# A change to a kernel

A Trainium2 kernel in raw Bass. Each change is traced through the code before it is run; then its result is given, and at the end why.

## The inputs

From the reference program:

~~~python
D_MODEL = 1024
BATCH = 1
SEQ = 128
DEPTH = 2
DEC_BATCH = 1
DEC_SEQ = 128
PAST_LEN = 128
GRID_W = 64
N_BRANCH = 4
BR_W = D_MODEL // N_BRANCH
MLA_HEADS = 4
MLA_NOPE = 64
MLA_ROPE = 32
MLA_QK = MLA_NOPE + MLA_ROPE
MLA_V = BR_W // MLA_HEADS
MLA_Q_LORA = 256
MLA_KV_LORA = 128
SC_W = BR_W
SC_K = 3
NA_HEADS = 4
NA_HD = BR_W // NA_HEADS
NA_W = NA_HEADS * NA_HD
NA_WIN_R = 8
NA_WIN_C = 16
CF_W = BR_W
CF_K = 31
D_FF = 3584
N_EXPERTS = 8
TOP_K = 2
D_FF_E = 3584
N_DENSE = (DEPTH + 1) // 2
N_MOE = DEPTH // 2
ROPE_THETA = 10000.0
EPS = 1e-6
Q_BLOCK = 128
DENSE_SWEEP_KEYS = 2048
_S1 = MLA_Q_LORA
_S2 = _S1 + MLA_KV_LORA + MLA_ROPE
_S3 = _S2 + 3 * SC_W
_S4 = _S3 + 3 * NA_W
_S5 = _S4 + 2 * CF_W
IN_COLS = _S5 + N_BRANCH * D_MODEL
IN_SPLITS = (_S1, _S2, _S3, _S4, _S5)
kernel_name = 'hybrid_diffusion_mla_natten_conv_step'
~~~

The reference program's inputs, by name, type and shape:

~~~text
x_prompt: float32 [1, 128, 1024]
x_sample: float32 [1, 128, 1024]
cache_mla_ckv: float32 [1, 2, 128, 128]
cache_mla_kpe: float32 [1, 2, 128, 32]
cache_na_k: float32 [1, 2, 128, 4, 64]
cache_na_v: float32 [1, 2, 128, 4, 64]
c: float32 [1, 1024]
c_ctx: float32 [1024]
w_ada: float32 [2, 1024, 6144]
b_ada: float32 [2, 6144]
g_norm1: float32 [2, 1024]
w_in: float32 [2, 1024, 6560]
g_qa: float32 [2, 256]
w_uq: float32 [2, 256, 384]
g_kva: float32 [2, 128]
w_ukv: float32 [2, 128, 512]
g_mla_q: float32 [2, 96]
g_mla_k: float32 [2, 96]
sc_w: float32 [2, 3, 256]
g_na_q: float32 [2, 64]
g_na_k: float32 [2, 64]
na_rpb: float32 [2, 4, 15, 31]
cf_w: float32 [2, 31, 256]
cf_b: float32 [2, 256]
cf_ln_g: float32 [2, 256]
cf_ln_b: float32 [2, 256]
w_br: float32 [2, 4, 256, 1024]
w_o: float32 [2, 1024, 1024]
g_norm2: float32 [2, 1024]
w_ff_gate: float32 [1, 1024, 3584]
w_ff_up: float32 [1, 1024, 3584]
w_ff_down: float32 [1, 3584, 1024]
w_router: float32 [1, 1024, 8]
w_e_gate: float32 [1, 8, 1024, 3584]
w_e_up: float32 [1, 8, 1024, 3584]
w_e_down: float32 [1, 8, 3584, 1024]
~~~

## The kernel

This version passes the check below. Parts that the changes do not touch are left out, as marked.

~~~python
import concourse.bass as bass
from concourse import mybir
from contextlib import ExitStack
F32 = mybir.dt.float32
F32R = mybir.dt.float32r
I32 = mybir.dt.int32
ALU = mybir.AluOpType
ACT = mybir.ActivationFunctionType
AX = mybir.AxisListType
P = 128
D = 1024
KT = D // P
# ... lines 13 to 25 left out
STRIP = 32
# ... lines 27 to 32 left out
TURNED_STRIPS = 3
# ... lines 34 to 40 left out
def strips_of(i):
    return ITEM_STRIPS[i] if isinstance(i, int) and i < NEXP else OVER_STRIPS
# ... lines 43 to 45 left out
def strips_before(i):
    return strips_of(i - 1) if isinstance(i, int) else TURNED_STRIPS
# ... lines 48 to 89 left out
def e_place(j, i):
    if isinstance(i, int) and i == 0:
        return j % FIRST_SLOTS
    return E_RING[(LOADS * (i - 1) + j if isinstance(i, int) else LOADS * (FIXED - 1) + j % LOOP_SLOTS) % E_SLOTS]
# ... lines 94 to 97 left out
    if q == STEPS - 1:
        return ("gate", "up")[r // 4], q, r % 4, None
    if q % 2 == 0:
        return ("up", "gate")[r // 4], q, r % 4, None
    return ("gate", "up")[r % 4 // 2], q, r % 2, r // 4
def split_end(kind, q):
# ... lines 104 to 109 stand in the diff
SCATTER_LAST = (B_TURN, B_GATE, B_Y, B_Y + 1)
E_SELECT = 2
MIXER = [("tok", 0, 2), ("na_qk", 0, 2), ("na_v", 0, 1), ("sc", 0, 2), ("sc", 1, 1), ("cf", 0, 2)] \
    + [("gates", c, 2) for c in range(8)] + [("branch", c, 2) for c in range(2)] + [("out", c, 2) for c in range(2)]
ADA_LEAD = (0, 2, 1, 3)
ADA_FIRST = len(ADA_LEAD)
ADA_MIX = {6: 4, 22: 5, 24: 6, 26: 7, 28: 8, 30: 9}
ADA_FF = {0: [(0, 10), (0, 11)]}
for _n, (_k, _c) in enumerate([("gate", 1), ("gate", 2), ("down", 0), ("gate", 3), ("down", 1), ("gate", 4),
# ... lines 119 to 129 left out
def plan_slots():
    slots = []
    for l in range(DEPTH):
# ... lines 133 to 138 left out
        if l == 0:
            for j, (kind, c) in enumerate(FFN):
# ... lines 141 to 149 left out
ADA_UNIT = []
MIX, FF = [[], []], []
for _s, (_kind, _l, _i, _n) in enumerate(SLOTS):
# ... lines 153 to 166 left out
def merged_at(h):
    first = 2 * (h - M_BR) - 2
    return range(max(first, 0), KT if h == M_O - 1 else first + 2)
# ... lines 170 to 172 left out
def build(nc, x_prompt, x_sample, cache_mla_ckv, cache_mla_kpe, cache_na_k, cache_na_v, c, c_ctx,
# ... lines 174 to 177 left out
    with ExitStack() as ctx:
        def sb(name, shape, dt=F32):
            return ctx.enter_context(nc.sbuf_tensor(name, shape, dt))
        def sem(name):
# ... lines 182 to 191 left out
        scaleT = sb("scaleT", [P, 2, KT, 2])
        small = sb("small", [P, 192])
        itab = sb("itab", [1, 2 + ITEMS], I32)
        minus_half = sb("minus_half", [P, 1])
        with ExitStack() as dense:
# ... lines 197 to 200 left out
            xT = dense.enter_context(nc.sbuf_tensor("xT", [P, KT, NT], F32))
# ... lines 202 to 210 left out
            cond32 = dense.enter_context(nc.sbuf_tensor("cond32", [P, KT, 32], F32))
# ... lines 212 to 220 left out
        xe_lo = sb("xe_lo", [P, KT, P], F32R)
        xe_hi = sb("xe_hi", [P, KT, P], F32R)
        ps = ctx.enter_context(nc.psum_tensor("ps", [P, 8, 512], F32))
# ... lines 224 to 228 left out
        sq = big[:, 0:2048].rearrange("p (k t) -> p k t", k=KT)
        hF = big[:, 2048:4096].rearrange("p (k t) -> p k t", k=KT)
# ... lines 231 to 258 left out
        xe = KTf[:, 0:KT * P].rearrange("p (k s) -> p k s", k=KT)
# ... lines 260 to 263 left out
        kpc = small[:, 128:160]
# ... lines 265 to 271 left out
        wr = qk[:, 0:64].rearrange("p (k e) -> p k e", k=KT)
# ... lines 273 to 281 left out
        earlier = QTf[:, 256:320].rearrange("p (e f) -> p e f", e=NEXP)
# ... lines 283 to 290 left out
        both = qk[:, 528:528 + 2 * VIRT].rearrange("p (t e) -> p t e", t=2)
# ... lines 292 to 294 left out
        before = big[:, 2048:2048 + 64 * LEVELS * LEVELS].rearrange("p (a e) -> p a e", a=8 * LEVELS)
# ... lines 296 to 302 left out
        raw_landed = [sem(f"raw_landed{i}") for i in range(RAW)]
        e_landed = [sem(f"e_landed{i}") for i in range(E_SLOTS)]
        (hi_piece, lo_piece, piece_used, consts_in, x_in, cond_in, vrow_in, small_in,
# ... lines 306 to 308 left out
         proj_read, pair_sum, merged_f, merged_hi, merged_lo, wo_read) = map(sem, (
# ... lines 310 to 313 left out
             "proj_read pair_sum merged_f merged_hi merged_lo wo_read").split())
        (stats_in, squared, qa_normed, na_ready, hank_in, bias_turned, bias_kept, latent_turned, latent_kept,
# ... lines 316 to 318 left out
         stored) = map(sem, (
             "stats_in squared qa_normed na_ready hank_in bias_turned bias_kept latent_turned latent_kept "
             "qkv_done qkv_kept qk_ready heads_turned heads_kept scores_done max_done exp_done "
             "probs_turned probs_kept o_done o_scaled o_turned o_hi o_lo b_ready b_hi b_lo cf_used "
             "conv_v conv_ready ln_sum ln_sq_done ln_sqsum ln_ms ln_sdone ln_z ln_th ln_o d_hi d_lo "
             "stored").split())
# ... lines 325 to 335 stand in the diff
            if kind == "ada":
                return (8, 512), cols(w_ada, l, 512 * i, 512)
            if kind == "tok":
                return (8, 416), cols(w_in, l, C_QA, 416)
            if kind == "na_qk":
                return (8, 512), cols(w_in, l, C_NA, 512)
# ... lines 342 to 399 left out
        def _(sp):
# ... lines 401 to 403 left out
            for s, (kind, l, i, n) in enumerate(SLOTS):
# ... lines 405 to 414 left out
            def given_back(j, i):
                kind, ch = E_LOADS[j]
                if isinstance(i, int) and i == 0 and kind != "down":
# ... lines 418 to 425 left out
            def item_loads(e, i):
                for j, (kind, ch) in enumerate(E_LOADS):
# ... lines 428 to 437 left out
                    if not isinstance(i, int):
# ... lines 439 to 448 left out
                    elif j == RAW + 2:
                        sp.wait_ge(stored, 64 * DEPTH)
                        sp.wait_ge(res_turned, 4)
# ... lines 452 to 462 left out
            for r in range(4):
                half = slice(512 * (r // 2), 512 * (r // 2) + 512)
                sp.wait_ge(out_ready, r + 1)
                sp.dma_start((y_prompt, y_sample)[r % 2][0, :, half], acc[:, r % 2, half]).then_inc(y_stored, 16)
            sp.wait_ge(y_stored, 64)
            sp.wait_ge(stored, 64 * DEPTH)
        @block.gpsimd
        def _(pool):
            pool.memset(cond32[:, :, :], 0.0).then_inc(setup, 1)
            pool.memset(ones[:, :], 1.0).then_inc(setup, 1)
            pool.memset(minus_half[:, :], -0.5).then_inc(setup, 1)
            pool.memset(scpad[:, :, :, :], 0.0).then_inc(setup, 1)
            pool.memset(cfpad[:, :, :, :], 0.0).then_inc(setup, 1)
            def load_vectors(l):
                for src, at, n in ((g_norm1[l], V_N1, 8), (g_norm2[l], V_N2, 8), (g_qa[l], V_QA, 2),
                                   (cf_b[l], V_CFB, 2), (cf_ln_g[l], V_LNG, 2), (cf_ln_b[l], V_LNB, 2)):
                    pool.dma_start(vrow[at:at + n, :], src.rearrange("(k p) -> k p", p=P)).then_inc(vrow_in, 16)
# ... lines 480 to 545 left out
        def _(act):
# ... lines 547 to 550 left out
            def hi(H, c_):
# ... lines 552 to 556 left out
                act.activation(h, part, ACT.Copy).then_inc(hi_piece, 1)
            act.wait_ge(cond_turned, 1)
            act.activation(small[:, 64:80], ps[:, 7, 0:16], ACT.Tanh, scale=0.5).then_inc(cond_th, 1)
            def keep_x():
                for b in range(4):
                    act.wait_ge(x_turned, b + 1)
                    act.activation(flat2(xT[:, 2 * b:2 * b + 2, :]), ps[:, b, :], ACT.Copy).then_inc(x_kept, 1)
# ... lines 564 to 573 left out
            def keep_vectors(m):
                dst, n = (badaT[:, m // 2, :], 48) if m % 2 else (vecT[:, m // 2, :], V_ROWS)
                act.wait_ge(v_turned, m + 1)
                act.activation(dst, ps[:, vector_bank(m), 0:n], ACT.Copy).then_inc(v_kept, 1)
            def keep_ada(a):
# ... lines 579 to 581 left out
                act.activation(ada_row(a), ps[:, ada_bank(a), :], ACT.Copy).then_inc(ada_kept, 1)
# ... lines 583 to 588 left out
            def keep_heads(u, d, first):
# ... lines 590 to 597 left out
                else:
                    act.activation(KTf[0:d, 1024:1536], ps[0:d, 4, :], ACT.Copy).then_inc(heads_kept, 1)
            def exps(u, scale):
                act.wait_ge(max_done, u + 1)
                for s in range(3):
                    for h in range(HEADS):
# ... lines 604 to 606 left out
                        act.activation(Pr[:, s, h, :], src, ACT.Exp, bias=small[:, 60 + b:61 + b], scale=scale,
                                       accum_out=small[:, 76 + b:77 + b]).then_inc(exp_done, 1)
# ... lines 609 to 617 left out
            def mixer_task(l, h):
# ... lines 619 to 625 left out
                if h == 3:
# ... lines 627 to 632 left out
                    act.activation(ckvT, ps[:, 5, 0:384], ACT.Copy).then_inc(latent_kept, 1)
                if h == 4:
# ... lines 635 to 639 left out
                    for s in range(2):
                        act.activation(KV[:, s, :], ps[:, 4 + s, :], ACT.Copy).then_inc(qkv_kept, 1)
                    act.wait_ge(qkv_kept, 5 * l + 2)
                    act.activation(heads_sq, qk[:, 0:768], ACT.Square).then_inc(squared, 1)
                if h == 5:
                    act.wait_ge(qkv_done, 2 * l + 2)
                    act.activation(KV[:, 2, :], ps[:, 4, :], ACT.Copy).then_inc(qkv_kept, 1)
# ... lines 647 to 665 left out
                if h == 12:
                    keep_probs(2 * l)
                    act.wait_ge(b_ready, l + 1)
                    act.activation(br_hi[:, 2:4, :], bc[:, 0:2, :], ACT.Copy).then_inc(b_hi, 1)
# ... lines 670 to 684 left out
                if h == 24:
# ... lines 686 to 688 left out
                    act.activation(flat2(br_hi[:, 6:8, :]), ln_sq, ACT.Copy, scale=0.5).then_inc(d_hi, 1)
# ... lines 690 to 695 left out
                if M_BR <= h < M_O:
                    for j in merged_at(h):
                        act.wait_ge(merged_f, 8 * l + j + 1)
                        act.activation(hT_hi[:, j, :], gates[:, 0, j, :], ACT.Copy, scale=0.5)\
                            .then_inc(merged_hi, 1)
            def ff_task(hh):
                kind, ch = FFN[hh // 2]
                q = hh % 2
                if kind == "gate":
# ... lines 705 to 707 left out
                    act.activation(ff_act[:, q, :], ps[:, q, :], ACT.Silu).then_inc(ff_act_done, 1)
                if kind == "up":
# ... lines 710 to 713 left out
                    act.activation(flat2(br_hi[:, a:a + 2, :]), ff_hid[:, q, :], ACT.Copy)\
# ... lines 715 to 757 left out
            act.activation(small[:, 190:191], minus_half[:, :], ACT.Exp)
            def split_hi(m):
# ... lines 760 to 762 left out
                act.activation(h, part, ACT.Copy).then_inc(hi_piece, 1)
            act.wait_ge(stored, 64 * DEPTH)
            for n, b in enumerate(RES_BANKS):
                t, half = res_part(n)
                dst = gate2[t] if n >= 4 else acc[:, t, :]
                act.wait_ge(res_turned, n + 1)
                act.activation(dst[:, 512 * half:512 * half + 512], ps[:, b, :], ACT.Copy).then_inc(res_kept, 1)
            for m in range(3):
                split_hi(m)
            act.wait_ge(hF_done, 16)
            for n, b in enumerate((0, 2, 1, 3)):
                act.wait_ge(h2_turned, n + 1)
                half = slice(64 * (b % 2), 64 * (b % 2) + 64)
                act.activation(h2tok[:, b // 2, :].rearrange("t (k q) -> t q k", k=KT)[:, half, :],
                               ps[:, 4 + b, :].rearrange("t (q k) -> t q k", k=KT), ACT.Copy)\
# ... lines 778 to 783 stand in the diff
                act.activation(xe[:, :, 0:STRIP * S].rearrange("p (b k) s -> p b k s", b=2),
                               ps[:, B_SIDE:B_SIDE + 2, 0:4 * STRIP * S].rearrange("p b (k s) -> p b k s", k=4),
                               ACT.Copy).then_inc(xe_kept, 1)
            def moved(dst, to, n, src):
                return act.activation(dst[to:to + n, :], src, ACT.Copy)
            def first_expert(more):
                def silu(ch, bank, used):
                    act.wait_ge(piece_used, 2 * HALVES + used)
                    act.activation(e_gates[ch % 2][:, :], ps[:, bank, :], ACT.Silu).then_inc(up_parted, 1)
                def keep_hidden(ch):
                    act.wait_ge(e_turn, ch + 1)
                    act.activation(hidT[:, ch % 2, :, :], ps[:, B_TURN, :].rearrange("p (k s) -> p k s", k=4),
                                   ACT.Copy).then_inc(e_kept, 1)
                for q in range(STEPS):
# ... lines 798 to 805 left out
                    if q == 2:
                        act.wait_ge(selT_t, 1)
                        act.activation(selT[:, :], ps[:, B_LAST, 0:NT], ACT.Copy).then_inc(selT_kept, 1)
# ... lines 809 to 813 left out
                act.activation(y_tok[:, 0:512], ps[:, B_Y, :], ACT.Copy).then_inc(y_first, 1)
                act.activation(y_tok[:, 512:1024], ps[:, B_Y + 1, :], ACT.Copy).then_inc(y_kept, 1)
            def experts(i, u, more):
                S = strips_of(i)
                rows = STRIP * S
                def silu(ch, bank):
                    act.wait_ge(gate_done, i * CHUNKS + (ch + 1 - CHUNKS))
                    return act.activation(e_gates[ch % 2][0:rows, :], ps[0:rows, bank, :], ACT.Silu)
                def up_moved(n, t):
                    act.wait_ge(part_done, u * (3 * PAIRS + 3) + (3 * n + t + 1))
                    return moved(up_part, STRIP * t, STRIP, ps[rows:P, UP_PARTS[t], :])
                def short_ready(ch):
# ... lines 826 to 829 left out
                    moved(up_part, 0, rows, ps[rows:P, short_bank(ch), :]).then_inc(up_parted, 1)
                def lone_ready(ch):
                    at = 2 * STRIP * (ch % 2)
                    bank = lone_bank(ch)
                    act.wait_ge(gate_done, i * CHUNKS + (ch + 1 - CHUNKS))
                    act.activation(e_gates[ch % 2][0:rows, :], ps[at:at + STRIP, bank, :], ACT.Silu)
# ... lines 836 to 838 left out
                    moved(up_part, 0, rows, ps[at + STRIP:at + 2 * STRIP, bank, :]).then_inc(up_parted, 1)
                def keep_hidden(ch):
                    turned = rows if isinstance(i, int) else STRIP * TURNED_STRIPS
                    act.wait_ge(e_turn, i * CHUNKS + (ch + 1))
                    act.activation(hidT[:, ch % 2, :, 0:turned],
                                   ps[:, B_TURN, 0:4 * turned].rearrange("p (k s) -> p k s", k=4),
                                   ACT.Copy).then_inc(e_kept, 1)
                for p in range(PAIRS):
# ... lines 847 to 862 left out
                    if p == 0:
                        turned = rows if isinstance(i, int) else STRIP * TURNED_STRIPS
                        act.wait_ge(selT_t, i + 1)
                        if not isinstance(i, int) or i:
                            act.wait_ge(sc_fill, i * 4)
                        act.activation(selT[0:turned, :], ps[0:turned, B_LAST, 0:NT], ACT.Copy).then_inc(selT_kept, 1)
# ... lines 869 to 888 left out
                act.activation(y_tok[0:rows, 0:512], ps[0:rows, B_Y, :], ACT.Copy).then_inc(y_first, 1)
                if S == 4:
                    act.activation(y_tok[0:rows, 512:1024], ps[0:rows, B_Y + 1, :], ACT.Copy).then_inc(y_kept, 1)
                else:
                    if S == 3:
                        for t in range(3):
                            ins = moved(y_part, STRIP * t, STRIP, ps[rows:P, Y_PARTS[t], :])
                        ins.then_inc(y_parted, 1)
# ... lines 897 to 906 stand in the diff
            act.wait_ge(tab_done, 1)
            n_items = act.value_load(itab[0:1, 0:1], min_val=NEXP, max_val=ITEMS)
            with act.Fori(THREES, n_items - OTHERS) as u:
                experts(u + OTHERS, u, OVER_STRIPS)
        @block.vector
        def _(dve):
# ... lines 913 to 918 left out
            def lo(H, c_):
                part, h, w = piece(H, c_)
                dve.wait_ge(hi_piece, 2 * H + c_ + 1)
                tt(w, part, h.bitcast(F32), ALU.subtract).then_inc(lo_piece, 1)
            dve.wait_ge(cond_th, 1)
            dve.wait_ge(setup, 1)
            link(ts(small[:, 64:80], small[:, 64:80], 0.5, 0.5, ALU.mult, ALU.add))
            tt(cond32[:, :, 0:2], small[:, 64:80].rearrange("p (g k) -> p k g", g=2),
# ... lines 927 to 939 left out
            def norm_scale(n, k, count):
                l, s = divmod(n, 2)
                dve.wait_ge(mod_kept, (k // 2 + 2, 10, 16, 24)[n])
                at = (V_N2 if s else V_N1) + k
                link(stt(scaleT[:, s, k:k + count, :], modT[:, l, 24 * s + 8 + k:24 * s + 8 + k + count, :], 1.0,
                         vecT[:, l, at:at + count].unsqueeze(2).to_broadcast([P, count, 2]), ALU.add, ALU.mult))
# ... lines 946 to 955 left out
            def norm_lo(n, k):
                dve.wait_ge(h_hi, 4 * n + k // 2 + 1)
                tt(hT_lo[:, k:k + 2, :], hF[:, k:k + 2, :], hT_hi[:, k:k + 2, :].bitcast(F32), ALU.subtract)\
# ... lines 959 to 962 left out
            def norm_apply(n, H=None):
                norm_scale(n, 0, KT)
# ... lines 965 to 967 left out
                for k in range(0, KT, 2):
                    if k + 2 < KT:
# ... lines 970 to 978 left out
            def first_norm():
                norm_root_inverse(0)
                for k in range(0, KT, 2):
# ... lines 982 to 995 left out
            def latents(l):
                dve.wait_ge(squared, 3 * l + 1)
                s = qk[:, 0:768].rearrange("p (g d) -> p g d", g=2)
                dve.tensor_reduce(small[:, 0:2], s[:, :, 0:256], AX.X, ALU.add)
                link(dve.tensor_reduce(small[:, 2:4], s[:, :, 256:384], AX.X, ALU.add))
                ts(small[:, 0:2], small[:, 0:2], 1.0 / QL, EPS, ALU.mult, ALU.add)
                ts(small[:, 2:4], small[:, 2:4], 1.0 / KVL, EPS, ALU.mult, ALU.add).then_inc(stats_in, 1)
                dve.wait_ge(pool_pow, 3 * l + 1)
                tt(tokA[:, :, 0:256], tokA[:, :, 0:256], wide_col(small[:, 0:2], 256), ALU.mult)
                link(tt(tokA[:, :, 256:384], tokA[:, :, 256:384], wide_col(small[:, 2:4], 128), ALU.mult))
# ... lines 1006 to 1008 left out
            def head_stats(l):
# ... lines 1010 to 1012 left out
                link(dve.tensor_reduce(small[:, 8:16], heads_sq.rearrange("p (a d) -> p a d", d=QK), AX.X, ALU.add))
# ... lines 1014 to 1024 left out
                ts(small[:, 8:28], small[:, 8:28], 1.0 / QK, EPS, ALU.mult, ALU.add).then_inc(stats_in, 1)
# ... lines 1026 to 1061 left out
            def na_stats(l):
# ... lines 1063 to 1066 left out
                ts(small[:, 32:48], small[:, 32:48], 1.0 / HD, EPS, ALU.mult, ALU.add).then_inc(stats_in, 1)
# ... lines 1068 to 1077 left out
            def softmax_max(u, scale):
# ... lines 1079 to 1094 left out
                ts(small[:, 68:72], small[:, 96:100], -scale, None, ALU.mult).then_inc(max_done, 1)
# ... lines 1096 to 1133 left out
            def mixer_task(l, h):
# ... lines 1135 to 1220 left out
                if M_BR <= h < M_O:
# ... lines 1222 to 1227 left out
                    for j in merged_at(h):
                        dve.wait_ge(merged_hi, 8 * l + j + 1)
                        stt(hT_lo[:, j, :], gates[:, 0, j, :], 0.5, hT_hi[:, j, :].bitcast(F32), ALU.mult,
                            ALU.subtract).then_inc(merged_lo, 1)
# ... lines 1232 to 1301 left out
            dve.tensor_copy(lg_row[0:NEXP, :], ps[0:NEXP, 0, 0:NT]).then_inc(lg_kept, 1)
            dve.wait_ge(lg_turned, 1)
# ... lines 1304 to 1316 left out
            dve.tensor_reduce(tq[:, 4:6], tmp, AX.X, ALU.add).then_inc(gap_done, 1)
            iota = consts[:, K_IOTA:K_IOTA + P]
            def slots_of(dst, src, q, S, done):
                rows = STRIP * S
# ... lines 1321 to 1323 left out
                ins.then_inc(done, 1)
# ... lines 1325 to 1328 left out
            dve.wait_ge(pair_exp, 1)
# ... lines 1330 to 1350 left out
            def caps_table():
# ... lines 1352 to 1364 left out
                link(tt(over, counts, cap, ALU.subtract))
# ... lines 1366 to 1386 left out
            def slot_table(values):
                if 0 in values:
                    dve.memset(tab[:, :, :, ITEMS:ITEMS + 1], 0.0)
                for q in values:
# ... lines 1391 to 1395 left out
                    else:
                        link(tt(both[:, :, NEXP:2 * NEXP], vals[:, 0, :, :],
                                cap.unsqueeze(1).to_broadcast([P, 2, NEXP]), ALU.subtract))
# ... lines 1399 to 1404 left out
            def add_scattered(i, done, parts=range(4), banks=SCATTER_BANKS):
                for r in parts:
                    half = slice(512 * (r // 2), 512 * (r // 2) + 512)
                    part = acc[:, r % 2, half]
                    gated = ps[:, banks[r], :]
                    dve.wait_ge(sc_fill, i * 4 + (r + 1))
                    tt(gated, gated, gate2[r % 2][:, half], ALU.mult).then_inc(sc_gated, 1)
                    dve.wait_ge(sc_gated, i * 4 + (r + 1))
                    tt(part, gated, part, ALU.add).then_inc(done, 1)
            def four(a):
                return a.rearrange("r (q k) -> r q k", k=4)
            def experts(i, u, more):
                S = strips_of(i)
                rows = STRIP * S
                prior = None if isinstance(i, int) and i == 0 else i - 1 if isinstance(i, int) else u + (OTHERS - 1)
                if prior is not None:
                    add_scattered(prior, item_added, range(2))
                for ch in range(CHUNKS):
                    dve.wait_ge(up_parted, i * CHUNKS + (ch + 1))
                    final = ch == CHUNKS - 1
                    if S <= 2 or S == 3 and (ch % 2 or final):
                        up = up_part[0:rows, :]
                    else:
                        dve.wait_ge(up_done, i * CHUNKS + (ch + 1 - CHUNKS))
                        up = ps[0:rows, B_LATE_UP if ch % 2 else B_UP, :]
                    if S == 3 and final:
                        dve.wait_ge(up_done, i * CHUNKS + (ch + 1 - CHUNKS))
                        tt(up, ps[0:rows, B_UP, :], up, ALU.add).then_inc(up_sum, 1)
                        dve.wait_ge(up_sum, u + 1)
                    tt(e_hiddens[ch % 2][0:rows, :].rearrange("r (k q) -> r q k", k=4), four(up),
                       four(e_gates[ch % 2][0:rows, :]), ALU.mult).then_inc(e_hid, 1)
                    if ch == 1 and prior is not None:
                        add_scattered(prior, item_added, range(2, 4))
                    if ch == E_SELECT + 1 and more is not None:
                        dve.wait_ge(selT_t, i + 1)
                        if isinstance(i, int) and i == FIXED - 1:
                            dve.memset(selg[:, :, OVER_CAP:STRIP * TURNED_STRIPS], 0.0)
                        select(i + 1, more)
                if S == 3:
                    dve.wait_ge(y_parted, u + 1)
                    tt(y_tok[0:rows, 512:1024], ps[0:rows, B_Y + 1, :], y_part[0:rows, :], ALU.add)\
                        .then_inc(y_kept, 1)
            def split_lo(m):
                _, part, h, w = split_piece(m)
                dve.wait_ge(hi_piece, 2 * HALVES + m + 1)
                tt(w, part, h.bitcast(F32), ALU.subtract).then_inc(lo_piece, 1)
# ... lines 1451 to 1455 left out
            def first_expert(more):
                for q in range(STEPS):
# ... lines 1458 to 1461 left out
                    if q == 4:
                        slot_table((0, 1))
                    if q == 5:
                        slot_table((2,))
                        dve.wait_ge(selT_t, 1)
                        select(1, more)
# ... lines 1468 to 1483 stand in the diff
            for i in range(1, FIXED):
                experts(i, threes_before(i), strips_of(i + 1))
            n_items = dve.value_load(itab[0:1, 0:1], min_val=NEXP, max_val=ITEMS)
            with dve.Fori(THREES, n_items - OTHERS) as u:
                experts(u + OTHERS, u, OVER_STRIPS)
            last = dve.value_load(itab[0:1, 1 + ITEMS:2 + ITEMS], min_val=NEXP - 1, max_val=ITEMS - 1)
            add_scattered(last, out_ready, range(4), SCATTER_LAST)
        @block.tensor
        def _(pe):
            mm = pe.matmul
            def mm3(out, a_hi, a_lo, b_hi, b_lo, start, stop, shared=False):
                mm(out, a_hi, b_hi, start=start, stop=False, skip_group_check=shared)
                mm(out, a_hi, b_lo, start=False, stop=False, skip_group_check=shared)
                return mm(out, a_lo, b_hi, start=False, stop=stop, skip_group_check=shared)
# ... lines 1498 to 1501 left out
            def keep_busy(bank, count, at=0):
                for _ in range(count):
                    mm(ps[:, bank, at:at + 256], consts[:, K_UP:K_UP + P], consts[:, K_ID:K_ID + 256], start=True,
                       stop=True)
# ... lines 1506 to 1528 left out
            def ada(a):
# ... lines 1530 to 1547 left out
                for r in range(2):
                    for j in range(4):
                        k = 4 * r + j
                        ins = mm(ps[32 * j:32 * j + 32, bank, :], cond32[:, k, :], raw[:, s % RAW, 512 * k:512 * k + 512],
                                 start=(r == 0), stop=(r == 1))
                ins.then_inc(ada_used, 1)
            def stat(n, pairs=range(4)):
                for p in pairs:
                    pe.wait_ge(sq_done, 4 * n + p + 1)
                    for k in (2 * p, 2 * p + 1):
                        ins = mm(ps[:, 0, 0:NT], ones[:, :], sq[:, k, :], start=(k == 0), stop=(k == KT - 1))
# ... lines 1559 to 1580 left out
            def scores(u, d):
                pe.wait_ge(heads_kept, 5 * (u + 1))
                for s in range(3):
                    for h in range(HEADS):
                        ins = mm(ps[:, 5 + s, TOK * h:TOK * h + TOK], QT[0:d, min(s, 1), h, :], KTt[0:d, s, h, :],
# ... lines 1586 to 1620 left out
            def attention_step(l, h):
# ... lines 1622 to 1648 left out
                if h == 5:
                    pe.wait_ge(qkv_kept, 5 * l + 4)
                    mm(ps[:, 4, :], ckvT[:, 256:384], wukv[:, :], start=True, stop=True).then_inc(qkv_done, 1)
# ... lines 1652 to 1694 left out
            def mixer_half(l, h):
# ... lines 1696 to 1708 left out
                for c_ in range(2):
# ... lines 1710 to 1750 left out
                    if l and h == 0 and c_:
                        keep_busy(7, 2)
            def ff(hh):
# ... lines 1754 to 1760 left out
                if kind == "gate":
                    done = [ADA_UNIT.index(u) for n in ADA_FF if 0 < n < hh for u in ADA_FF[n]]
                    if done:
                        pe.wait_ge(mod_kept, max(done) + 1)
                for c_ in range(2):
                    pe.wait_ge(lo_piece, 2 * FF[hh] + c_ + 1)
                    _, wh, wl = piece(FF[hh], c_)
                    if kind == "down":
                        x = 4 * (ch % 2) + 2 * q + c_
                        first, last = (ch, q, c_) == (0, 0, 0), (ch, q, c_) == (CHUNKS - 1, 1, 1)
                        for j in range(KT):
# ... lines 1772 to 1776 left out
                    else:
                        bank = 2 * (kind == "up") + q
                        for k in range(KT):
                            if hh == c_ == 0 and k % 2 == 0:
                                if k:
                                    keep_busy(7, 4 if k == 2 else 3)
                                normed(1, k)
                            ins = mm3(ps[:, bank, NT * c_:NT * c_ + NT], wh[:, k, :], wl[:, k, :],
                                      hT_hi[:, k, :], hT_lo[:, k, :], k == 0, k == KT - 1)
# ... lines 1786 to 1802 left out
            keep_busy(2, 4)
            ada(3)
            keep_busy(2, 1)
            turn_ada(3)
            keep_busy(2, 5)
            for H in range(HALVES):
# ... lines 1809 to 1816 left out
                if n:
                    keep_busy(7, 6)
# ... lines 1819 to 1824 left out
            for n, b in enumerate(RES_BANKS):
                t, half = res_part(n)
                if n >= 6:
                    pe.wait_ge(res_kept, RES_BANKS.index(b) + 1)
                for k in range(4 * half, 4 * half + 4):
# ... lines 1830 to 1832 left out
                    else:
                        ins = mm(out, modT[:, 1, 40 + k, t:t + 1].to_broadcast([P, P]), ident, start=True, stop=True)
                ins.then_inc(res_turned, 1)
            pe.wait_ge(router_in, 32)
            for p in range(4):
                pe.wait_ge(hF_done, 12 + p + 1)
                for k in (2 * p, 2 * p + 1):
                    ins = mm(ps[0:NEXP, 0, 0:NT], wr[:, k, :], hF[:, k, :], start=(k == 0), stop=(k == KT - 1))
                if p == 3:
                    ins.then_inc(lg_done, 1)
                if p % 2 == 0:
                    pe.wait_ge(res_kept, 4 if p == 0 else 8)
                for g in range(2):
# ... lines 1846 to 1849 left out
                    if p == 3 and g == 0:
                        pe.wait_ge(lg_kept, 1)
                        for t in range(2):
                            ins = turn(ps[:, 2, 8 * t:8 * t + 8], lg_row[0:NEXP, tok(t)])
                        ins.then_inc(lg_turned, 1)
            keep_busy(1, 3)
            pe.wait_ge(mask_done, 1)
            upper = consts[:, K_UP:K_UP + P]
            mm(ps[:, 1, 0:16], upper, mask.rearrange("p t e -> p (t e)"), start=True, stop=False)
            mm(ps[:, 1, 8:16], ones[:, :], mask[:, 0, :], start=False, stop=True).then_inc(pos_done, 1)
# ... lines 1860 to 1872 stand in the diff
                    ins = turn(ps[0:STRIP * turned, B_LAST, TOK * t:TOK * t + TOK], selg[:, t, 0:STRIP * turned])
                ins.then_inc(selT_t, 1)
            def strip(bank, t):
                return ps[STRIP * t:STRIP * t + STRIP, bank, :]
            def landed(kind, ch, i, u):
                j, w = e_load(kind, ch, i)
                place = e_place(j, i)
                if isinstance(i, int):
# ... lines 1881 to 1886 left out
            def gate_up(S, q, i, u):
# ... lines 1888 to 1891 left out
                k0, depth = (0, KT) if single else (4 * (q % 2), 4)
# ... lines 1893 to 1900 left out
                if S == 4:
                    for n in range(wide):
                        for w, bank, done in ((wg, (B_GATE, B_LATE)[n], gate_done), (wu, (B_UP, B_LATE_UP)[n], up_done)):
                            for k in range(depth):
                                for t in range(4):
                                    ins = mm(strip(bank, t), tokens(k0 + k, t), cols(w, k, n), start=first and k == 0,
                                             stop=last and k == depth - 1)
                            if last:
                                ins.then_inc(done, 1)
                if S == 3 and single:
                    for r in range(12):
                        t, k = divmod(r, 4)
                        ins = mm(strip(UP_PARTS[t], 3), tokens(4 + k, t), wu[:, 4 + k, :], start=(k == 0),
# ... lines 1914 to 1917 left out
                        for t in range(3):
                            ins = mm(strip(bank, t), tokens(k, t), w[:, k, :], start=(k == 0), stop=(k == end))
                        if k == end and r >= 7:
                            ins.then_inc(gate_done if r == 7 else up_done, 1)
                if S == 3 and not single:
                    for r in range(12):
                        n, k = divmod(r, 4)
                        w, half, bank, done = ((wg, 0, B_GATE, gate_done), (wu, 0, B_UP, up_done),
                                               (wg, 1, B_LATE, gate_done))[n]
                        ins = mm(strip(UP_PARTS[n], 3), tokens(k0 + k, n), cols(wu, k, 1), start=first and k == 0,
# ... lines 1928 to 1930 left out
                        for t in range(3):
                            ins = mm(strip(bank, t), tokens(k0 + k, t), cols(w, k, half), start=first and k == 0,
# ... lines 1933 to 1935 left out
                        if last and k == 3:
                            ins.then_inc(done, 1)
                if S == 2:
                    for n in range(wide):
                        bank = short_bank(ch + n)
                        for k in range(depth):
                            for t in range(2):
                                ins = mm(strip(bank, t), tokens(k0 + k, t), cols(wg, k, n), start=first and k == 0,
# ... lines 1944 to 1946 left out
                            for t in range(2):
                                ins = mm(strip(bank, 2 + t), tokens(k0 + k, t), cols(wu, k, n), start=first and k == 0,
# ... lines 1949 to 1951 left out
                if S == 1:
                    for k in range(depth):
                        end = last and k == depth - 1
                        for n in range(wide):
                            for w, s, done in ((wg, 2 * n, gate_done), (wu, 2 * n + 1, up_done)):
                                ins = mm(strip(lone_bank(ch), s), tokens(k0 + k, 0), cols(w, k, n),
                                         start=first and k == 0, stop=end)
                                if end:
                                    ins.then_inc(done, 1)
                if not last:
                    ins.then_inc(step_done, 1)
            def split_gate_up(q):
# ... lines 1964 to 1966 left out
                for m in range(8 * q, 8 * q + 8):
# ... lines 1968 to 1970 left out
                    for x in range(2):
# ... lines 1972 to 1978 left out
                        ins = mm3(ps[:, bank, :], xe_hi[:, k, :], xe_lo[:, k, :], wh_x, wl_x, k == 0, k == KT - 1)
                    ins.then_inc(piece_used, 1)
            def turn_hidden(S, ch, i):
                rows = STRIP * (S if isinstance(i, int) else TURNED_STRIPS)
                pe.wait_ge(e_hid, i * CHUNKS + (ch + 1))
                for k in range(4):
                    ins = turn(ps[:, B_TURN, rows * k:rows * k + rows], e_hiddens[ch % 2][0:rows, P * k:P * k + P])
                ins.then_inc(e_turn, 1)
            def down(S, ch, i, u):
# ... lines 1988 to 1994 left out
                if first and (not isinstance(i, int) or i):
                    pe.wait_ge(item_added, i * 4)
                rounds = max(4, 2 * S)
                for r in range(rounds):
                    if r == rounds - (1 if S <= 2 else 2) and not last:
                        turn_hidden(S, ch + 1, i)
                    if S == 1:
                        for n in range(2):
                            ins = mm(strip(B_Y + n, n), hidden(r, 0), half(r, n), start=first and r == 0,
                                     stop=last and r == 3)
                        continue
                    if S == 2:
                        for t in range(4):
                            ins = mm(strip(B_Y + t // 2, t), hidden(r, t % 2), half(r, t // 2), start=first and r == 0,
# ... lines 2009 to 2011 left out
                    for t in range(S):
                        ins = mm(strip(B_Y + n, t), hidden(k, t), half(k, n), start=first and k == 0,
                                 stop=last and k == (1 if n and S == 3 else 3))
                    if S == 3:
                        t, k = divmod(r, 2)
                        ins = mm(strip(Y_PARTS[t], 3), hidden(2 + k, t), half(2 + k, 1), start=first and k == 0,
                                 stop=last and k == 1)
                ins.then_inc(down_done, 1)
            def scatter(i, S, parts=range(4), banks=SCATTER_LAST):
                rows = STRIP * S
# ... lines 2022 to 2024 left out
                for r in parts:
                    if r == (2 if banks == SCATTER_LAST else 0):
                        pe.wait_ge(y_kept, i + 1)
                    mm(ps[:, banks[r], :], selT[0:rows, TOK * (r % 2):TOK * (r % 2) + TOK],
                       y_tok[0:rows, 512 * (r // 2):512 * (r // 2) + 512], start=True, stop=True).then_inc(sc_fill, 1)
# ... lines 2030 to 2036 stand in the diff
                        scatter(prior, strips_before(i), range(2), SCATTER_BANKS)
                    if q == 1:
                        if prior is not None:
                            pe.wait_ge(item_added, i * 4 - 2)
                            scatter(prior, strips_before(i), range(2, 4), SCATTER_BANKS)
                        turn_hidden(S, 0, i)
                    if q > 1:
                        down(S, q - 2, i, u)
                down(S, CHUNKS - 2, i, u)
# ... lines 2046 to 2056 stand in the diff
                if q > 1:
                    down(4, q - 2, 0, 0)
            down(4, CHUNKS - 2, 0, 0)
            pe.wait_ge(selT_kept, 1)
            gather(2, strips_of(1), strips_of(1))
            down(4, CHUNKS - 1, 0, 0)
            for i in range(1, FIXED):
                experts(i, threes_before(i), strips_of(i + 1))
# ... lines 2065 to 2074 left out
def shape_constants():
# ... lines 2076 to 2087 left out
    for a, pos in enumerate((n // GRID_W, n % GRID_W)):
# ... lines 2089 to 2099 left out
def kernel(**inputs):
# ... lines 2101 to 2110 left out
    for i, shape in enumerate(_OUTS):
# ... lines 2112 to 2116 left out
~~~

## The check

Each version is built for the chip and then run in the instruction-level simulator with its race detector on. The run must end, and the outputs must be finite and agree with the reference within bounds. A version can fail by a data race, a semaphore race, a deadlock, NaN or inf, wrong values, a read of memory that it has not written, or a refusal by the build. The simulator fills memory that was never written with NaN and refuses most reads of bytes that still belong to an earlier tile.

## Change 1, to the kernel above

~~~diff
--- before.py
+++ after.py
@@ -104,6 +104,7 @@
     return max(m for m in range(8 * q, 8 * q + 8) if split_part(m)[0] == kind) + 1
 B_GATE, B_UP, B_TURN, B_Y, B_SIDE, B_LAST = 0, 1, 2, 3, 5, 7
 B_LATE, B_LATE_UP = B_SIDE, B_SIDE + 1
+FIRST_XE = (B_TURN, B_Y + 1)
 UP_PARTS = (B_GATE, B_UP, B_LATE)
 Y_PARTS = (B_Y, B_Y + 1, B_LAST)
 SCATTER_BANKS = (B_Y, B_Y + 1, B_Y, B_Y + 1)
@@ -325,11 +326,11 @@
         (ff_sum, selg_done, counted, step_done, ff_act_done, ff_hid_done, ff_hi, ff_lo, ff_read, lg_done, h2_turned, h2_kept,
          mask_done, pos_done, tab_done, staged, sel_done, selT_t, selT_kept, xe_t, xe_kept,
          gate_done, up_done, part_done, up_parted, up_sum, e_hid, e_turn, e_kept, down_done, y_parted, y_first, y_kept, sc_fill,
-         res_turned, res_kept, sc_gated, pair_exp, item_added, out_ready, y_stored, lg_kept, lg_turned, gap_done, xe_split) = map(sem, (
+         res_turned, res_kept, sc_gated, pair_exp, item_added, out_ready, y_stored, lg_kept, lg_turned, gap_done, xe_split, xe_half, xe_high) = map(sem, (
              "ff_sum selg_done counted step_done ff_act_done ff_hid_done ff_hi ff_lo ff_read lg_done h2_turned h2_kept "
              "mask_done pos_done tab_done staged sel_done selT_t selT_kept xe_t xe_kept "
              "gate_done up_done part_done up_parted up_sum e_hid e_turn e_kept down_done y_parted y_first y_kept sc_fill "
-             "res_turned res_kept sc_gated pair_exp item_added out_ready y_stored lg_kept lg_turned gap_done xe_split").split())
+             "res_turned res_kept sc_gated pair_exp item_added out_ready y_stored lg_kept lg_turned gap_done xe_split xe_half xe_high").split())
         def cols(w, l, a, n):
             return w[l, :, a:a + n].rearrange("(k p) n -> p k n", p=P)
         def slot_parts(kind, l, i):
@@ -778,6 +779,7 @@
                     .then_inc(h2_kept, 1)
             act.wait_ge(gap_done, 1)
             act.activation(tq[:, 4:6], tq[:, 4:6], ACT.Exp).then_inc(pair_exp, 1)
+            act.activation(small[:, 189:190], minus_half[:, :], ACT.Silu)
             split_hi(3)
             def keep_gathered(n, S):
                 act.wait_ge(xe_t, n)
@@ -897,10 +899,10 @@
                     else:
                         act.activation(y_tok[0:rows, 512:1024], ps[rows:2 * rows, B_Y + 1, :], ACT.Copy)\
                             .then_inc(y_kept, 1)
-            act.wait_ge(xe_t, 1)
-            act.activation(xe_hi[:, :, :].rearrange("p (b k) s -> p b k s", b=2),
-                           ps[:, B_SIDE:B_SIDE + 2, :].rearrange("p b (k s) -> p b k s", k=4),
-                           ACT.Copy).then_inc(xe_kept, 1)
+            for b, done in enumerate((xe_half, xe_t)):
+                act.wait_ge(done, 1)
+                act.activation(xe_hi[:, 4 * b:4 * b + 4, :].rearrange("p k s -> p (k s)"), ps[:, FIRST_XE[b], :],
+                               ACT.Copy).then_inc(xe_high, 1)
             first_expert(strips_of(1))
             for i in range(1, FIXED):
                 experts(i, threes_before(i), strips_of(i + 1))
@@ -1468,16 +1470,17 @@
                     for r in range(4, 12 if q < STEPS - 1 else 8):
                         if q % 2 and r == 8:
                             first_hidden(q - 1, 8 * q + 4)
-                        if q % 2 and r == 11:
+                        if q % 2 and r == 9:
                             first_hidden(q, 8 * q + 8)
                         split_lo(8 * q + r)
                 first_hidden(CHUNKS - 1, 8 * STEPS)
-            for m in range(3):
-                split_lo(m)
-            dve.wait_ge(xe_kept, 1)
-            tt(xe_lo[:, :, :].rearrange("p (b k) s -> p b k s", b=2),
-               ps[:, B_SIDE:B_SIDE + 2, :].rearrange("p b (k s) -> p b k s", k=4),
-               xe_hi[:, :, :].bitcast(F32).rearrange("p (b k) s -> p b k s", b=2), ALU.subtract).then_inc(xe_split, 1)
+            split_lo(0)
+            for b in range(2):
+                dve.wait_ge(xe_high, b + 1)
+                tt(xe_lo[:, 4 * b:4 * b + 4, :].rearrange("p k s -> p (k s)"), ps[:, FIRST_XE[b], :],
+                   xe_hi[:, 4 * b:4 * b + 4, :].bitcast(F32).rearrange("p k s -> p (k s)"), ALU.subtract)\
+                    .then_inc(xe_split, 1)
+                split_lo(b + 1)
             split_lo(3)
             first_expert(strips_of(1))
             dve.wait_ge(res_kept, 8)
@@ -1860,13 +1863,16 @@
             mm(ps[:, 3, 16:24], ones[:, :], mask[:, 0, :], start=True, stop=False)
             mm(ps[:, 3, 16:24], ones[:, :], mask[:, 1, :], start=False, stop=True).then_inc(counted, 1)
             pe.wait_ge(h2_kept, 4)
-            def gather(n, S, turned):
+            def gather(n, S, turned, banks=(B_SIDE, B_SIDE + 1)):
                 rows = STRIP * S
                 pe.wait_ge(sel_done, n)
                 for k in range(KT):
                     for t in range(2):
-                        ins = mm(ps[:, B_SIDE + k // 4, rows * (k % 4):rows * (k % 4) + rows],
+                        at = rows * (k % (KT // len(banks)))
+                        ins = mm(ps[:, banks[k * len(banks) // KT], at:at + rows],
                                  h2tok[:, t, P * k:P * k + P], sel[:, t, 0:rows], start=(t == 0), stop=(t == 1))
+                    if isinstance(n, int) and n == 1 and k == 3:
+                        ins.then_inc(xe_half, 1)
                 ins.then_inc(xe_t, 1)
                 pe.wait_ge(selg_done, n)
                 for t in range(2):
@@ -2030,7 +2036,7 @@
             def experts(i, u, more):
                 S = strips_of(i)
                 prior = None if isinstance(i, int) and i == 0 else i - 1 if isinstance(i, int) else u + (OTHERS - 1)
-                pe.wait_ge(xe_kept, i + 1)
+                pe.wait_ge(xe_kept, i)
                 for q in range(STEPS):
                     gate_up(S, q, i, u)
                     if q == 0 and prior is not None:
@@ -2046,11 +2052,10 @@
                 pe.wait_ge(selT_kept, i + 1)
                 gather(i + 2, more, more if isinstance(i, int) and i < FIXED - 1 else TURNED_STRIPS)
                 down(S, CHUNKS - 1, i, u)
-            gather(1, strips_of(0), strips_of(0))
-            keep_busy(2, 4)
-            pe.wait_ge(xe_kept, 1)
-            pe.wait_ge(xe_split, 1)
+            gather(1, strips_of(0), strips_of(0), FIRST_XE)
             for q in range(STEPS):
+                if q < 2:
+                    pe.wait_ge(xe_split, q + 1)
                 split_gate_up(q)
                 if q == 1:
                     turn_hidden(4, 0, 0)
~~~

### Trace

1. Hunks in order.
- `FIRST_XE = (B_TURN, B_Y + 1)`: a new tuple of PSUM banks 2 and 4.
- Two semaphores are added, `xe_half` and `xe_high`; both the unpacking list and the name string end with them in the same order.
- ACT gets a `Silu` into `small[:, 189:190]` before `split_hi(3)`.
- ACT's single copy of banks 5 and 6 to `xe_hi` becomes two copies, from banks 2 and 4, that increment `xe_high`. `xe_kept` is no longer incremented here.
- DVE: `r == 11` becomes `r == 9` for `first_hidden(q, 8 * q + 8)`. The `xe_lo` subtraction becomes two, interleaved with `split_lo`.
- PE: `gather` takes `banks` and raises `xe_half` after k = 3 of gather 1. `experts` waits `xe_kept >= i`. `keep_busy(2, 4)` and two waits go, and `xe_split >= q + 1` is waited for q = 0 and 1.

2. Gather addressing. With S = 4, rows = 128. For two banks, `at = rows * (k % 4)` and the bank is `banks[k * 2 // 8]`. At k = 0 this is bank 2, column 0; k = 3 bank 2, column 384; k = 4 bank 4, column 0; k = 7 bank 4, columns 384 to 511. Each output is within one bank. For the default banks the index is `k // 4`, as before. The `start` at t = 0 clears bits of the whole bank, but earlier k groups there are already complete and the data stays.

3. Are banks 2 and 4 free when gather 1 writes? Bank 2 last held `ps[:, 2, 8 * t:8 * t + 8]`, the turned logits that DVE consumes after `lg_turned`. Gather 1 follows `mask_done` and `sel_done`. The old `keep_busy(2, 4)` also wrote bank 2, but only after that same `sel_done` wait, so the new write has the same ordering against DVE's readers. Bank 4 was last read by ACT in the `h2tok` copies (`ps[:, 4 + b, :]`, b = 0), and `pe.wait_ge(h2_kept, 4)` stands before the gather. Bank 3 carries `counted` and is not touched by the new pair.

4. Does ACT read a complete bank? `xe_half` sits on the t = 1 matmul of k = 3, attached to the matmul itself. The Trainium skill on the TensorE says that matmuls complete in program order, so all eight matmuls into bank 2 have landed. ACT then reads bank 2 while PE writes bank 4, and the skill's PSUM page makes collisions a matter of the same bank and quadrant, so these do not meet. The second copy waits `xe_t >= 1`, raised at k = 7. No instruction carries both increments, since k = 3 is not the last.

5. DVE against ACT on those banks. DVE waits `xe_high >= 1`, then reads bank 2 and `xe_hi[:, 0:4]`; ACT may then be in bank 4. DVE waits `xe_high >= 2` before bank 4. The same-bank reads are separated. Operands: one PSUM tensor and one SBUF tensor per subtraction, fp32, 512 wide on each side, so the one-PSUM-input rule is kept. The four-k slices flatten contiguously.

6. PE's readers. At q = 0 PE waits `xe_split >= 1`, so k = 0 to 3 of `xe_lo` and, through `xe_high`, of `xe_hi` exist. Does `split_gate_up(0)` read only k = 0 to 3? Its k line is among the left-out ones. The printed `split_part` gives for even q four parts per kind with no half (`r % 4`, None), and for odd q two parts per kind and half (`r % 2`, `r // 4`). `gate_up` uses `(4 * (q % 2), 4)`. With two products per part (`for x in range(2)`), even q before the last step covers four k for two chunks, and odd q the other four. That makes q = 0 need k 0 to 3 and q = 1 need k 4 to 7, which matches waits of 1 and 2.

7. Does the step-0 product overwrite a bank still being read? Four accumulators for a chunk pair stay open over q = 0 and 1. The printed names suggest 0, 1, 5, 6, and the move of the gather away from 5 and 6 agrees, though the line assigning `bank` is left out. Banks 5 and 6 were last read by ACT's `h2tok` copies, closed by `h2_kept` 4. Bank 2 is next written by `turn_hidden(4, 0, 0)`, which follows `split_gate_up(1)` and thus `xe_split >= 2`. Bank 4 is next written by `down` at q = 2, later still. Both subtractions are finished by then.

8. The `xe_kept` count. Gather 1 no longer adds one. `keep_gathered(2, ...)` raises it to 1 for item 1, and `experts(1)` waits 1; item 2 waits 2 after the third gather; in the loop, item i waits i after gather i + 1. The register form is only `i`. Too high a wait would hang and too low a one would race; the shift is exact. Another waiter in left-out lines cannot be ruled out, but none is printed.

9. Does the new DVE order lock? DVE runs `split_lo(0)`, waits for ACT's copy 0, then `split_lo(1)`, copy 1, `split_lo(2)`, `split_lo(3)`. ACT runs `split_hi(0..2)`, the `gap_done` wait, the exponential, `Silu`, `split_hi(3)`, then the copies. A cycle would need `split_hi(3)` to wait for something behind ACT's copy 0, such as `split_lo(1)` or PE's use of a part. Its wait lines are left out. Four high parts were prepared before PE used any of these, and writing the high part only reads the raw bytes, so no printed line makes that edge. `lo_piece` still rises in the order m = 0, 1, 2, 3.

10. `first_hidden` at r = 9. Take q = 1: parts 12 to 16 have been split when `first_hidden(1, 16)` is called, and it needs parts up to 15 used. PE needs only `lo` 8 to 15 for that, all issued before. PE's next wait is `turn_hidden(4, 0, 0)` on `e_hid >= 1`, given by the r = 8 call. For q = 3: 28 to 32 are split, and 32 uses are needed. For q = 5: 44 to 48 split, 48 uses needed. Could ACT's silu be stuck behind a `split_hi` that needs parts 8q + 9 used? With four or more slots, `split_hi(8q + 11)` needs only 8q + 8 uses, so parts up to 8q + 7.

11. Do buffers stay safe under that move? `e_hiddens[1]` for chunk 3 was last read by the turn of chunk 1, inside `down(4, 0, ...)` at q = 2. PE issues that before `split_gate_up(3)`, so 32 uses imply it is over. An earlier call only moves DVE's read of `e_gates` forward of later splits, which tightens reuse.

12. The `Silu` write. `small` has 192 columns, so 189 exists. `minus_half` comes from Pool's setup, and ACT already reads it for column 190. No printed line uses column 189. The result is finite. The following `split_hi` is a Copy, which the skill's ScalarE page says is in every table set. Two extra semaphores are few beside the 256 on the core, of which some are reserved, though the full count cannot be formed.

13. Weighing. No printed line yields a fault. The riskiest new access is PE's use of half of `xe_hi`/`xe_lo` at q = 0, closed by `pe.wait_ge(xe_split, q + 1)` with the split order of `split_part`; next comes the `xe_kept` shift, closed by `pe.wait_ge(xe_kept, i)`. The remaining doubt is in left-out lines: the bank choice of the split product and possible other waiters. The forecast is that the version passes.

Verdict before the run: it passes the check (chance of passing: 86 in 100).

### Result

The version passed the check. It also gave the right result on a Trainium2 chip.

## Why change 1 passed

A near version failed with a data race:

~~~text
PsumBankConflict: PSUM bank conflict (core 0): Activation READ(ps) and the earlier PE WRITE(ps) both use PSUM bank 6, partitions 0-31, and nothing orders them: the earlier instruction is PE instruction #5839 and engine Activation is only synchronized with PE instructions through #5831.
Prior Instruction I-11678 :  PE Matmult out=[dt.float32@ps_set+3072:[[4096, 128], [1, 512]]] in=[dt.float32r@whi_set+512:[[4096, 128], [1, 512]], dt.float32r@xe_lo_set:[[1024, 128], [1, 128]]] start_tensor_calc=False stop_tensor_calc=False tile_size=(128, 128) tile_position=(0, 0)  update:S[piece_used]++1
[cut]
~~~

From that version to this one:

~~~diff
--- before.py
+++ after.py
@@ -105,4 +105,5 @@
 B_GATE, B_UP, B_TURN, B_Y, B_SIDE, B_LAST = 0, 1, 2, 3, 5, 7
 B_LATE, B_LATE_UP = B_SIDE, B_SIDE + 1
+FIRST_XE = (B_TURN, B_Y + 1)
 UP_PARTS = (B_GATE, B_UP, B_LATE)
 Y_PARTS = (B_Y, B_Y + 1, B_LAST)
@@ -901,5 +902,5 @@
             for b, done in enumerate((xe_half, xe_t)):
                 act.wait_ge(done, 1)
-                act.activation(xe_hi[:, 4 * b:4 * b + 4, :].rearrange("p k s -> p (k s)"), ps[:, B_SIDE + b, :],
+                act.activation(xe_hi[:, 4 * b:4 * b + 4, :].rearrange("p k s -> p (k s)"), ps[:, FIRST_XE[b], :],
                                ACT.Copy).then_inc(xe_high, 1)
             first_expert(strips_of(1))
@@ -1477,5 +1478,5 @@
             for b in range(2):
                 dve.wait_ge(xe_high, b + 1)
-                tt(xe_lo[:, 4 * b:4 * b + 4, :].rearrange("p k s -> p (k s)"), ps[:, B_SIDE + b, :],
+                tt(xe_lo[:, 4 * b:4 * b + 4, :].rearrange("p k s -> p (k s)"), ps[:, FIRST_XE[b], :],
                    xe_hi[:, 4 * b:4 * b + 4, :].bitcast(F32).rearrange("p k s -> p (k s)"), ALU.subtract)\
                     .then_inc(xe_split, 1)
@@ -1863,10 +1864,11 @@
             mm(ps[:, 3, 16:24], ones[:, :], mask[:, 1, :], start=False, stop=True).then_inc(counted, 1)
             pe.wait_ge(h2_kept, 4)
-            def gather(n, S, turned):
+            def gather(n, S, turned, banks=(B_SIDE, B_SIDE + 1)):
                 rows = STRIP * S
                 pe.wait_ge(sel_done, n)
                 for k in range(KT):
                     for t in range(2):
-                        ins = mm(ps[:, B_SIDE + k // 4, rows * (k % 4):rows * (k % 4) + rows],
+                        at = rows * (k % (KT // len(banks)))
+                        ins = mm(ps[:, banks[k * len(banks) // KT], at:at + rows],
                                  h2tok[:, t, P * k:P * k + P], sel[:, t, 0:rows], start=(t == 0), stop=(t == 1))
                     if isinstance(n, int) and n == 1 and k == 3:
@@ -2051,5 +2053,5 @@
                 gather(i + 2, more, more if isinstance(i, int) and i < FIXED - 1 else TURNED_STRIPS)
                 down(S, CHUNKS - 1, i, u)
-            gather(1, strips_of(0), strips_of(0))
+            gather(1, strips_of(0), strips_of(0), FIRST_XE)
             for q in range(STEPS):
                 if q < 2:
~~~

The easiest place to break is the overlap that the change creates. PE now starts the first expert's step 0 after `pe.wait_ge(xe_split, q + 1)` with q = 0, when only the first half of the gathered tokens has been split. At that time ACT and DVE may still have to read the second half out of PSUM.

The near version left that half in `ps[:, B_SIDE + b, :]`, so b = 1 was bank 6. Its message shows a step-0 product (it increments `piece_used` and reads `xe_lo_set`) writing `ps_set+3072`, which is 3072 / 512 = bank 6, against an ACT read of bank 6 that nothing orders after it. The reading ACT instruction is not named; likely it is the second `xe_hi` copy.

Here `FIRST_XE = (B_TURN, B_Y + 1)` and `gather(1, strips_of(0), strips_of(0), FIRST_XE)` put the halves in banks 2 and 4. The printed later writers of those banks, `turn_hidden(4, 0, 0)` at q = 1 and `down` from q = 2, come after the second `xe_split` wait. The rule, that unordered accesses of two engines to one bank and quadrant collide, is in the message and on the PSUM skill page. The old code was protected by `pe.wait_ge(xe_split, 1)`, raised after both banks had been read and waited for before any product. This version passed in the simulator and on the chip.

The trace in hindsight. The forecast was right. Step 7 decided it: it asked whether step-0 products write a bank still being read, and named banks 5 and 6 as theirs; the message confirms bank 6. Step 11 is wrong in "tightens reuse": calling `first_hidden` before the splits r = 9 and 10 lets DVE read `e_gates` and write `e_hiddens` earlier, which frees `e_gates` earlier and makes the reuse of `e_hiddens` more pressing; its safety rests on the 32 uses counted there. Step 3 is wrong that the new write to bank 2 has the same ordering against DVE's readers as the old `keep_busy(2, 4)`: that call stood after the whole of gather 1 and so also after `pe.wait_ge(selg_done, n)`, while the new gather writes bank 2 after `sel_done` alone; that DVE is done with bank 2 by then rests on left-out lines and on the pass. Steps 6, 7, 9 and 10 leaned on left-out lines: the k order, the product's bank, the waits of `split_hi`, the slot count. The pass settles the doubt about a lock and about other waiters on `xe_kept` for this run.

To carry over. When a wait is split so that a consumer starts on half of the data, check which PSUM banks the consumer's first writes use, and that the half still being read lies in none of them.
